# A change to a kernel

A Trainium2 kernel in raw Bass. Each change is traced through the code before it is run; then its result is given, and at the end why.

## The inputs

From the reference program:

~~~python
D_MODEL = 1024
BATCH = 1
SEQ = 256
DEPTH = 1
GRID_W = 64
Q_BLOCK = 128
ROPE_THETA = 10000.0
EPS = 1e-6
H_A = 8
QK_NOPE = 64
QK_ROPE = 32
V_DIM_A = 64
Q_LORA = 256
KV_LORA = 128
H_B = 8
KV_B = 2
HD_B = 64
D_FF = 4 * D_MODEL
PLE_DIM = 256
IN_SPLITS = [Q_LORA, KV_LORA + QK_ROPE, H_B * HD_B, KV_B * HD_B, KV_B * HD_B, D_MODEL, D_MODEL]
D_IN = sum(IN_SPLITS)
DEPTH_2 = 2
BLOCK_Q = 128
D_FF_2 = 2816
GLA_HEADS = 4
GLA_DK = 64
GLA_DV = 128
GLA_GATE_RANK = 16
GLA_GATE_NORMALIZER = 16.0
GLA_CHUNK = 64
FOX_HEADS = 8
FOX_DH = 64
DSA_HEADS = 16
DSA_DH = 64
DSA_LATENT = 256
IDX_HEADS = 8
IDX_DIM = 64
TOPK_MAX = 256
T5_BUCKETS = 32
T5_MAX_DIST = 128
N_EVEN = (DEPTH_2 + 1) // 2
N_ODD = DEPTH_2 // 2
EVEN_SIZES = (GLA_HEADS * GLA_DK, GLA_HEADS * GLA_DK, GLA_HEADS * GLA_DV, GLA_HEADS * GLA_DV, GLA_GATE_RANK,
              FOX_HEADS * FOX_DH, FOX_HEADS * FOX_DH, FOX_HEADS * FOX_DH, FOX_HEADS)
D_IN_EVEN = sum(EVEN_SIZES)
D_IN_ODD = sum(ODD_SIZES)
def setup_inputs(seed=0):
    out = dict(first_inputs(seed))
    for name, value in second_inputs(seed + 1).items():
        if name != "x":
            out[name + "_2"] = value
    return out
def setup_inputs(seed=0):
    import zlib
    import numpy as np
    out = dict(_drawn_inputs(seed))
    spreads = {}
    factors = {'g_mix': 3.051,
     'g_qa': 4.685,
     'g_kva': 3.415,
     'g_qn': 5.531,
     'g_kn': 4.638,
     'g_ple': 3.424,
     'gla_b_gate_2': 4.844,
     'gla_norm_g_2': 3.801,
     'mla_kv_norm_g_2': 7.814,
     'final_norm_g_2': 2.722}
    for name, (base, spread) in spreads.items():
        noise = np.random.default_rng([zlib.crc32(name.encode()), seed]).standard_normal(out[name].shape)
        drawn = base * np.exp(spread * noise) if base else spread * noise
        out[name] = __import__('jax').numpy.asarray(drawn.astype(out[name].dtype))
    for name, factor in factors.items():
        out[name] = (out[name] * factor).astype(out[name].dtype)
    return out
~~~

## The kernel

This version passes the check below. Parts that the changes do not touch are left out, as marked.

~~~python
from contextlib import ExitStack
import concourse.bass as bass
from concourse import mybir
import numpy as np
F = mybir.dt.float32
R = mybir.dt.float32r
ACT = mybir.ActivationFunctionType
ALU = mybir.AluOpType
AX = mybir.AxisListType
S = 256
D = 1024
CW = 2048
NRAW = 3
NHL = 4
EPS = 1e-6
NEG = -1e30
GONE = -3e38
H2 = 2816
def plan():
    out = []
    def cols(tag, w, k, c0, n, kts=None):
        out.append((tag, [(w, 128 * t, c0, n) for t in (kts or range(k))]))
# ... lines 23 to 28 stand in the diff
    cols("wqb", "w_qb", 2, 0, 768)
    cols("wkvb", "w_kvb", 1, 0, 1024)
    for g in range(8):
        cols(f"gate{g}", "w_in", 8, 1184 + 256 * g, 256)
# ... lines 33 to 56 stand in the diff
    for g in range(2):
        cols(f"go{g}", "even_in", 8, 1024 + 256 * g, 256)
    cols("qg", "even_in", 8, 0, 256)
    cols("kg", "even_in", 8, 256, 256)
    for n, c0 in (("qf", 1552), ("kf", 2064)):
# ... lines 62 to 69 stand in the diff
    cols("kwi", "odd_in", 8, 1792, 72)
    for g in range(2):
        cols(f"qi{g}", "odd_in", 8, 1280 + 256 * g, 256)
    for g in range(4):
# ... lines 74 to 81 stand in the diff
             cosA=(896, 64), sinA=(960, 64), cosB=(1024, 128), sinB=(1152, 128), hot=(1280, 512), sel=(1792, 1024),
             mhalf=(2816, 16))
NCONST = 2832
GAIN = dict(g_mix=(0, 8), g_qa=(8, 2), g_kva=(10, 1), g_mlp=(11, 8), g_ple=(19, 8), n00=(27, 8), n01=(35, 8),
            n02=(43, 8), n10=(51, 8), n11=(59, 8), n12=(67, 8), g_gla=(75, 1), g_ckv=(76, 2))
NGAIN = 78
def constants():
# ... lines 89 to 96 left out
    put("ident", np.eye(128))
    put("tri", le)
    put("ones", np.ones((128, 128)))
# ... lines 100 to 111 left out
    def tok(a):
# ... lines 113 to 127 left out
class Lane:
    def __init__(self, sem):
        self.sem, self.n, self.q, self.seen = sem, 0, [], {}
    def add(self, fn, after, mark=True):
        waits = []
        todo = list(after)
        while todo:
# ... lines 135 to 137 left out
            elif w is not None and self.seen.get(w[0].name, 0) < w[1]:
                self.seen[w[0].name] = w[1]
                waits.append(w)
        self.q.append((waits, fn, self.sem if mark else None, 1))
        if mark:
            self.n += 1
            return (self.sem, self.n)
        return None
    def dma(self, out, in_, sem, value, after):
        self.add(lambda e: e.dma_start(out, in_), after, mark=False)
        waits, fn, _, _ = self.q.pop()
        self.q.append((waits, fn, sem, 16))
        return (sem, value)
    def play(self, eng):
        for waits, fn, sem, by in self.q:
# ... lines 153 to 155 left out
            if sem is not None:
                ins.then_inc(sem, by)
def program(nc, W, XIN, PT_IN, CST, GNS, GQK, GFIN, GFIN2, GLAG, FOXB, T5, OUT):
    P = plan()
    with ExitStack() as ctx:
        def sb(name, shape, dt=F):
            return ctx.enter_context(nc.sbuf_tensor(name, shape, dt))
        def sem(name):
            return ctx.enter_context(nc.semaphore(name))
        ps = [ctx.enter_context(nc.psum_tensor(f"ps{i}", [128, 512], F)) for i in range(8)]
        raw = sb("raw", [128, NRAW, CW])
        whi = sb("whi", [128, NHL, CW], R)
        wlo = sb("wlo", [128, NHL, CW], R)
        X = sb("X", [128, 2, D])
        xn = sb("xn", [128, 2, D])
        xnf = xn[:, :, :].rearrange("p t d -> p (t d)")
        hh = sb("hh", [128, 8, S], R)
        hl = sb("hl", [128, 8, S], R)
        cst = sb("cst", [128, NCONST])
        gns = sb("gns", [128, NGAIN])
        pbuf = sb("pbuf", [128, 3, 512])
        ptb = sb("ptb", [128, 2, 512])
# ... lines 178 to 183 stand in the diff
        scratch = nc.dram_tensor("t5_rows", [16, 512], F, kind="Internal")
        PE, AC, VE, PO, SP = [Lane(sem(n)) for n in ("s_pe", "s_act", "s_dve", "s_pool", "s_sp")]
        s_raw = [sem(f"s_raw{i}") for i in range(NRAW)]
        s_in = sem("s_in")
        s_x = sem("s_x")
        s_misc = sem("s_misc")
        s_t5w = sem("s_t5w")
        s_bias = [sem(f"s_bias{i}") for i in range(3)]
        s_gf = sem("s_gf")
        s_out = sem("s_out")
        def C(name, rows=128):
            o, n = CONST[name]
            return cst[0:rows, o:o + n]
        def G(name):
            o, n = GAIN[name]
            return gns[:, o:o + n]
        def far(o, n):
            return fa[:, o:o + n]
        def rar(o, n):
            return ra[:, o:o + n]
        def vcopy(o, i, *w):
            return VE.add(lambda e: e.tensor_copy(o, i), w)
        def vtt(o, a, b, op, *w):
            return VE.add(lambda e: e.tensor_tensor(o, a, b, op), w)
        def vts(o, a, s1, s2, op0, op1, *w):
            if s2 is None:
                return VE.add(lambda e: e.tensor_scalar(o, a, s1, None, op0), w)
            return VE.add(lambda e: e.tensor_scalar(o, a, s1, s2, op0, op1), w)
        def vstt(o, a, s, b, op0, op1, *w):
            return VE.add(lambda e: e.scalar_tensor_tensor(out=o, in0=a, scalar=s, in1=b, op0=op0, op1=op1), w)
# ... lines 214 to 219 left out
        def act(o, i, f, *w, scale=1.0, bias=None, accum=None):
            if bias is None and accum is None:
                return AC.add(lambda e: e.activation(o, i, f, scale=scale), w)
            if accum is None:
                return AC.add(lambda e: e.activation(o, i, f, bias=bias, scale=scale), w)
            if bias is None:
                return AC.add(lambda e: e.activation(o, i, f, scale=scale, accum_out=accum), w)
            return AC.add(lambda e: e.activation(o, i, f, bias=bias, scale=scale, accum_out=accum), w)
        def ppow(o, a, n, *w):
            ex = C("mhalf")[:, 0:1].to_broadcast([128, n])
            return PO.add(lambda e: e.tensor_tensor(o, a, ex, ALU.pow), w)
        def mm(o, l, r, first, last, *w, mark=False):
            return PE.add(lambda e: e.matmul(o, l, r, start=first, stop=last, skip_group_check=True), w, mark)
        def tp(o, i, *w, mark=False):
            n = i.shape[0]
            ident = C("ident")[0:n, 0:n]
            return PE.add(lambda e: e.transpose(o, i, ident), w, mark)
        free = {b: [] for b in range(8)}
        def all_now():
            return [(l.sem, l.n) for l in (PE, AC, VE, PO) if l.n]
        loaded, ready, used = {}, {}, {}
        width = [sum(n for *_, n in pieces) for _, pieces in P]
        def load(i):
            if i < len(P):
                k = i % NRAW
                loaded[i] = SP.dma(raw[:, k, 0:width[i]], W[i, :, 0:width[i]], s_raw[k], 16 * (i // NRAW + 1),
                                   [ready.get(i - NRAW)])
        def split(i):
            if i < len(P):
                r, h, l = (a[:, i % n, 0:width[i]] for a, n in ((raw, NRAW), (whi, NHL), (wlo, NHL)))
                t = act(h, r, ACT.Copy, loaded[i], used.get(i - NHL))
                ready[i] = vtt(l, r, h.bitcast(F), ALU.subtract, t)
                load(i + NRAW)
        at = [0]
        def take(tag):
            i = at[0]
# ... lines 256 to 264 stand in the diff
            return mm(o, ll, rh, False, last, mark=mark)
        def gemm_b(tag, xh, xl, nk, wd, outs, *w):
            i = take(tag)
            s = i % NHL
            w = (ready[i],) + w
            for f, o in enumerate(outs):
                for k in range(nk):
                    c = k * wd + f * 128
                    t = mm3(o, whi[:, s, c:c + 128], wlo[:, s, c:c + 128], xh[:, k, :], xl[:, k, :],
                            k == 0, k == nk - 1, *w, mark=(f == len(outs) - 1 and k == nk - 1))
                    w = ()
            done(i, t)
            return t
        def gemm_a(tag, xh, xl, ks, wd, outs, first, last, *w):
            i = take(tag)
            s = i % NHL
            w = (ready[i],) + w
            for n, k in enumerate(ks):
                for t in range(2):
                    tk = slice(128 * t, 128 * t + 128)
                    for c, o in enumerate(outs[t]):
                        a = n * wd + c * 512
                        b = min(a + 512, (n + 1) * wd)
                        tok = mm3(o, xh[:, k, tk], xl[:, k, tk], whi[:, s, a:b], wlo[:, s, a:b],
                                  first and n == 0, last and n == len(ks) - 1, *w,
                                  mark=(n == len(ks) - 1 and t == 1 and c == len(outs[t]) - 1))
                        w = ()
            done(i, tok)
            return tok
        def wide_a(tag, xh, xl, banks, *w):
            outs = [[ps[b][:, :]] for b in banks]
            gemm_a(tag + ".0", xh, xl, range(4), 512, outs, True, False, *w, [free[b] for b in banks])
            return gemm_a(tag + ".1", xh, xl, range(4, 8), 512, outs, False, True)
        def norm_stat(src, d, junk, o, *w):
            ss = [act(junk(t), src(t), ACT.Square, *w, accum=st[:, t:t + 1]) for t in range(2)]
            m = vts(st[:, 2:4], st[:, 0:2], 1.0 / d, EPS, ALU.mult, ALU.add, *ss)
            return ppow(o, st[:, 2:4], 2, m)
        def norm_t(src, d, gain, oh, ol, *w, banks=(0, 1, 2, 3)):
            nk = d // 128
            r = norm_stat(src, d, lambda t: xn[:, t, 0:d], st[:, 4:6], *w)
            y = [vts(xn[:, t, 0:d], src(t), st[:, 4 + t:5 + t], None, ALU.mult, None, r) for t in range(2)]
            toks = []
            for k0 in range(0, nk, 2):
                b = banks[(k0 // 2) % len(banks)]
                kk = range(k0, min(k0 + 2, nk))
                for k in kk:
                    for t in range(2):
                        c = (k - k0) * 256 + t * 128
                        tr = tp(ps[b][:, c:c + 128], xn[:, t, k * 128:(k + 1) * 128], y, free[b],
                                mark=(k == kk[-1] and t == 1))
                hs = [act(oh[:, k, :], ps[b][:, (k - k0) * 256:(k - k0 + 1) * 256], ACT.Copy, tr, *w,
                          scale=gain[:, k:k + 1]) for k in kk]
                for k in kk:
                    lo = vstt(ol[:, k, :], ps[b][:, (k - k0) * 256:(k - k0 + 1) * 256], gain[:, k:k + 1],
                              oh[:, k, :].bitcast(F), ALU.mult, ALU.subtract, hs, *w)
# ... lines 320 to 335 stand in the diff
            off = (0, 128) if causal else (0, 256)
            kl = (128, 256) if causal else (256, 256)
            tot = off[1] + kl[1]
            s1, s2, p3, pt, pv, ex, pair = {}, {}, {}, {}, {}, {}, {}
            outs = []
            def scores(h):
                hd = heads[h]
                b = h % 3
                for t in range(2):
                    o = ps[b][:, off[t]:off[t] + kl[t]]
                    more = hd.get("more")
                    s1[h] = mm(o, hd["q"](t), hd["k"](kl[t]), True, more is None, *w, free[b],
                               mark=(t == 1 and more is None))
                    if more is not None:
                        s1[h] = mm(o, more(t)[0], more(t)[1], False, True, mark=(t == 1))
            def soft(h):
                hd = heads[h]
                b = h % 3
                sl = h % 3
                if hd.get("ev") is not None:
                    src = stt[:, h % 2, 0:tot]
                    e = hd["ev"](ps[b], src, s1[h], ex.get(h - 2))
                    free[b] = [e]
                else:
                    src = ps[b][:, 0:tot]
                    e = s1[h]
                c = 16 + 6 * (h % 8)
                nm, sm, rs = st[:, c:c + 2], st[:, c + 2:c + 4], st[:, c + 4:c + 6]
# ... lines 364 to 411 left out
        SPX = AC.dma(X[:, :, :], XIN.rearrange("(t p) d -> p t d", p=128), s_x, 16, [])
# ... lines 413 to 417 left out
        IN = (s_in, k)
# ... lines 419 to 422 left out
        n1 = norm_t(lambda t: X[:, t, :], D, G("g_mix"), hh, hl, SPX, IN)
# ... lines 424 to 437 left out
        for c, bs in ((0, (4, 5)), (1, (6, 7))):
# ... lines 439 to 443 left out
        t0 = gemm_a("z2", hh, hl, range(8), 160, [[ps[0][:, 0:160]], [ps[1][:, 0:160]]], True, True, free[0], free[1])
# ... lines 445 to 449 left out
        nck = norm_t(lambda t: z[:, t, 256:384], 128, G("g_kva"), ckh, ckl, zt, (PE.sem, PE.n), banks=(3,))
        outs = [[ps[4][:, :], ps[5][:, 0:256]], [ps[6][:, :], ps[7][:, 0:256]]]
        t0 = gemm_a("wqb", cqh, cql, range(2), 768, outs, True, True, ncq, [free[b] for b in (4, 5, 6, 7)])
# ... lines 453 to 517 left out
        free[0] = [y]
# ... lines 519 to 529 left out
        sq = tmp[:, 0:1280].rearrange("p (t c) -> p t c", t=2)
        toks = []
# ... lines 532 to 575 left out
        free[3] = [y]
# ... lines 577 to 590 left out
        now = all_now()
# ... lines 592 to 599 left out
        mt = []
        ma = far(4096, 2048).rearrange("p (s c) -> p s c", s=4)
        last_g = (PE.sem, PE.n)
        for c in range(2):
            toks = []
            for n, nm in enumerate(("oa", "ob")):
                i = take(f"{nm}{c}")
                s = i % NHL
                for f in range(4):
                    b = (4, 5)[f // 2] if n == 0 else (6, 7)[f // 2]
                    for k in range(4):
                        a = k * 512 + f * 128
                        t0 = mm3(ps[b][:, 256 * (f % 2):256 * (f % 2) + 256], whi[:, s, a:a + 128], wlo[:, s, a:a + 128],
                                 oh[:, 4 * n + k, :], ol[:, 4 * n + k, :], k == 0, k == 3, ready[i], at1, free[b],
                                 mark=(k == 3 and f % 2 == 1))
                    if f % 2:
                        toks.append(t0)
                done(i, t0)
            for f2 in range(2):
                fs = 4 * c + 2 * f2
                m1, m2 = ma[:, 2 * f2, :], ma[:, 2 * f2 + 1, :]
                a = vtt(m1, ps[4 + f2][:, :], sg[:, fs:fs + 2, :].rearrange("p a b -> p (a b)"), ALU.mult, toks[f2], gt, now, mt)
                b = vtt(m2, ps[6 + f2][:, :], sg[:, 8 + fs:10 + fs, :].rearrange("p a b -> p (a b)"), ALU.mult, toks[2 + f2])
                free[4 + f2], free[6 + f2] = [a], [b]
                a = vtt(m1, m1, m2, ALU.add, a, b)
# ... lines 625 to 710 stand in the diff
        glT = fa[0:17, 48:304]
        gk = far(304, 512).rearrange("p (t c) -> p t c", t=2)
        ga, ge = far(816, 512), far(1328, 512)
        lf = far(1840, 16).rearrange("p (t c) -> p t c", t=2)
        la, lb = far(1856, 16), far(1872, 16)
        vg = far(1888, 1024).rearrange("p (t c) -> p t c", t=2)
        go = far(2912, 1024)
# ... lines 718 to 727 left out
        nFT = fa[0:8, 10592:10848]
        Ft = far(10848, 16).rearrange("p (t c) -> p t c", t=2)
        mh = rar(0, 2048).rearrange("p (k c) -> p k c", k=8)
        ml = rar(2048, 2048).rearrange("p (k c) -> p k c", k=8)
        t0 = gemm_a("small", hh, hl, range(8), 24, [[ps[0][:, 0:24]], [ps[1][:, 0:24]]], True, True, nm, free[0], free[1])
# ... lines 733 to 741 left out
        free[2] = [g1]
        for t in range(2):
            t0 = mm(ps[3][:, 256 * t:256 * t + 256], glT[:, 128 * t:128 * t + 128], gw[:, :], True, True, g1, IN, free[3],
                    mark=(t == 1))
# ... lines 746 to 752 left out
        free[3] = [lg]
# ... lines 754 to 756 left out
        t0 = wide_a("vg", hh, hl, (4, 5))
# ... lines 758 to 772 left out
        free[2] = [y]
# ... lines 774 to 779 left out
        t0 = gemm_b("qg", hh, hl, 8, 256, [ps[0][:, 0:256], ps[0][:, 256:512]], free[0])
        yq = vstt(qd.rearrange("p r c -> p (r c)"), ps[0][:, :], 0.125, eG.rearrange("p r c -> p (r c)"),
                  ALU.mult, ALU.mult, t0, e1)
        free[0] = [yq]
        t0 = gemm_b("kg", hh, hl, 8, 256, [ps[1][:, 0:256], ps[1][:, 256:512]], free[1])
        yk = vtt(kdc.rearrange("p r c -> p (r c)"), ps[1][:, :], enG.rearrange("p r c -> p (r c)"), ALU.mult, t0, e2)
        ye = vtt(ke.rearrange("p r c -> p (r c)"), ps[1][:, :], eE.rearrange("p r c -> p (r c)"), ALU.mult, e3)
        free[1] = [ye]
        mm(ps[3][0:8, 0:256], lf[:, 0, :], cst[:, CONST["tri"][0]:CONST["tri"][0] + 256], True, False, lff, free[3])
        t0 = mm(ps[3][0:8, 128:256], lf[:, 1, :], C("tri"), False, True, mark=True)
        yf = vts(nFT, ps[3][0:8, 0:256], -1.0, None, ALU.mult, None, t0)
        free[3] = [yf]
        mm(ps[3][:, 0:8], C("tri"), lf[:, 0, :], True, True, free[3])
        mm(ps[3][:, 8:16], C("ones"), lf[:, 0, :], True, False)
        t0 = mm(ps[3][:, 8:16], C("tri"), lf[:, 1, :], False, True, mark=True)
        yF = vcopy(Ft, ps[3][:, 0:16].rearrange("p (t c) -> p t c", t=2), t0)
        free[3] = [yF]
# ... lines 797 to 805 left out
        ya = []
# ... lines 807 to 816 left out
        free[6] = [y]
# ... lines 818 to 830 left out
        gm = []
        og, ov = xnf[:, 0:1024].rearrange("p (s c) -> p s c", s=2), xnf[:, 1024:2048].rearrange("p (s c) -> p s c", s=2)
# ... lines 833 to 859 left out
        now = all_now()
# ... lines 861 to 863 left out
        ft = [now]
        for n, (nme, dst, sc) in enumerate((("qf", qf, 0.125), ("kf", kf, 1.0))):
            for g in range(2):
                b = 2 * n + g
                t0 = gemm_b(f"{nme}{g}", hh, hl, 8, 256, [ps[b][:, 0:256], ps[b][:, 256:512]], free[b])
                y = act(dst[:, 2 * g:2 * g + 2, :], ps[b][:, :].rearrange("p (h c) -> p h c", h=2), ACT.Copy, t0, now,
                        scale=sc)
                free[b] = [y]
                ft.append(y)
        t0 = wide_a("vf", hh, hl, (4, 5))
        for t in range(2):
            y = act(vf[:, t, :], ps[4 + t][:, :], ACT.Copy, t0, now)
            free[4 + t] = [y]
            ft.append(y)
        cm = C("cm")
        def head_f(h):
            lo = 64 * (h % 2)
            def ev(bank, src, t, w):
                vstt(src[:, 0:128], bank[:, 0:128], Ft[:, 0, h:h + 1], cm[:, 128:256], ALU.add, ALU.add, t, w)
                return vstt(src[:, 128:384], bank[:, 128:384], Ft[:, 1, h:h + 1], cm, ALU.add, ALU.add)
            return dict(q=lambda t: qf[lo:lo + 64, h // 2, 128 * t:128 * t + 128],
                        k=lambda n: kf[lo:lo + 64, h // 2, 0:n],
# ... lines 886 to 896 stand in the diff
        kT = far(2048, 2048).rearrange("p (k c) -> p k c", k=8)
        vv = far(4096, 2048).rearrange("p (t c) -> p t c", t=2)
        ck = far(6144, 512).rearrange("p (t c) -> p t c", t=2)
        qiT = far(6656, 1024).rearrange("p (k c) -> p k c", k=4)
        kiT = far(7680, 256)
        ki = far(7936, 256).rearrange("p (t c) -> p t c", t=2)
        wi = far(8192, 16).rearrange("p (t c) -> p t c", t=2)
# ... lines 904 to 907 left out
        top = [st[:, 200 + 8 * t:208 + 8 * t] for t in range(2)]
        bring = far(9360, 768).rearrange("p (s c) -> p s c", s=3)
        bsum = far(10128, 1152).rearrange("p (s c) -> p s c", s=3)
        t0 = mm(ps[0][0:16, :], t5s[:, :], C("hot", 32), True, True, IN, free[0], mark=True)
        y = vcopy(fa[0:16, 10592:11104], ps[0][0:16, :], t0, now)
        free[0] = [y]
        t5w = PO.dma(scratch.ap(), fa[0:16, 10592:11104], s_t5w, 16, [y])
        t0 = gemm_a("ckv", hh, hl, range(8), 256, [[ps[1][:, 0:256]], [ps[2][:, 0:256]]], True, True, nm, free[1], free[2])
        cy = []
        for t in range(2):
            y = act(ck[:, t, :], ps[1 + t][:, 0:256], ACT.Copy, t0, now)
            free[1 + t] = [y]
            cy.append(y)
        t0 = gemm_a("kwi", hh, hl, range(8), 72, [[ps[3][:, 0:72]], [ps[0][:, 0:72]]], True, True, free[3], free[0])
# ... lines 922 to 929 left out
        for g in range(2):
            t0 = gemm_b(f"qi{g}", hh, hl, 8, 256, [ps[1 + g][:, 0:256], ps[1 + g][:, 256:512]], free[1 + g])
            y = act(qiT[:, 2 * g:2 * g + 2, :], ps[1 + g][:, :].rearrange("p (h c) -> p h c", h=2), ACT.Copy, t0, now,
                    scale=0.125)
# ... lines 934 to 938 left out
        free[3] = [y]
# ... lines 940 to 944 left out
        av, rt = None, {}
# ... lines 946 to 999 left out
        t0 = gemm_a("uv", ch, cl, range(2), 1024, accs, True, True, [free[b] for b in range(4)])
# ... lines 1001 to 1009 left out
        def bias_load(h):
            k = h % 3
            src = bass.AP(sapp.tensor, 512 * h + 128, [[1, 128], [1, 256]])
            tk = PO.dma(bring[:, k, :], src, s_bias[k], 16 * (h // 3 + 1), [t5w, ba.get(h - 3), mk, uvt])
            for t in range(2):
# ... lines 1015 to 1017 left out
                ba[h] = PO.add(lambda e, o=o, back=back, m_=m_: e.tensor_tensor(o, back, m_, ALU.add),
                               [tk, mk, bu.get(h - 3)])
        def head_d(h):
            lo = 64 * (h % 2)
            def ev(bank, src, t, w):
                bu[h] = vtt(src, bank[:, 0:384], bsum[:, h % 3, :], ALU.add, t, w, ba[h])
                if h + 3 < 16:
                    bias_load(h + 3)
                return bu[h]
            return dict(q=lambda t: qT[lo:lo + 64, h // 2, 128 * t:128 * t + 128],
                        k=lambda n: kT[lo:lo + 64, h // 2, 0:n],
                        v=lambda k: vv[:, k, 64 * h:64 * h + 64], ev=ev)
# ... lines 1030 to 1044 stand in the diff
        def _(e):
            SP.play(e)
            e.wait_ge(*out)
            e.wait_ge(*t5w)
        @block.tensor
        def _(e):
            PE.play(e)
        @block.scalar
# ... lines 1053 to 1058 left out
        def _(e):
            PO.play(e)
def layout(inputs):
    a = {k: np.asarray(v) for k, v in inputs.items()}
    w = {n: a[n][0] for n in ("w_in", "w_qb", "w_kvb", "w_oa", "w_ob", "w_o", "w_up", "w_down", "w_ple_gate", "w_ple")}
    for layer in range(2):
        for half in range(2):
            w[f"ffn_in{layer}{half}"] = a["ffn_w_in_2"][layer, half]
            w[f"ffn_out{layer}{half}"] = a["ffn_w_out_2"][layer, half]
# ... lines 1068 to 1075 left out
        for name, r0, c0, n in pieces:
# ... lines 1077 to 1098 left out
def kernel(**inputs):
# ... lines 1100 to 1103 left out
    args = [nc.dram_tensor(n, a.shape, mybir.dt.from_np(a.dtype), kind="ExternalInput").ap() for n, a in arrays.items()]
    args.append(nc.dram_tensor("out_dram", (S, D), F, kind="ExternalOutput").ap())
# ... lines 1106 to 1108 left out
~~~

## The check

Each version is built for the chip and then run in the instruction-level simulator with its race detector on. The run must end, and the outputs must be finite and agree with the reference within bounds. A version can fail by a data race, a semaphore race, a deadlock, NaN or inf, wrong values, a read of memory that it has not written, or a refusal by the build. The simulator fills memory that was never written with NaN and refuses most reads of bytes that still belong to an earlier tile.

## Change 1, to the kernel above

~~~diff
--- before.py
+++ after.py
@@ -23,6 +23,18 @@
     def wide(tag, w, c0):
         for part in range(2):
             cols(f"{tag}.{part}", w, 8, c0, 512, range(4 * part, 4 * part + 4))
+    def halves(*tags):
+        for part in range(2):
+            for tag, w, c0 in tags:
+                cols(f"{tag}.{part}", w, 8, c0, 512, range(4 * part, 4 * part + 4))
+    def grouped(n, ups, tag, w):
+        for g in range(n):
+            for u, src, c0 in ups:
+                cols(f"{u}{g}", src, 8, c0 + 256 * g, 256)
+            if 1 <= g < n - 2:
+                cols(f"{tag}{g - 1}", w, 0, 0, 1024, (2 * g - 2, 2 * g - 1))
+        for g in range(n - 3, n):
+            cols(f"{tag}{g}", w, 0, 0, 1024, (2 * g, 2 * g + 1))
     wide("z0", "w_in", 0)
     wide("z1", "w_in", 512)
     cols("z2", "w_in", 8, 1024, 160)
@@ -33,24 +45,16 @@
     for c in range(2):
         cols(f"oa{c}", "w_oa", 4, 512 * c, 512)
         cols(f"ob{c}", "w_ob", 4, 512 * c, 512)
-    wide("o0", "w_o", 0)
-    wide("o1", "w_o", 512)
-    for g in range(17):
-        if g < 16:
-            cols(f"up{g}", "w_up", 8, 256 * g, 256)
-        if g >= 1:
-            cols(f"dn{g - 1}", "w_down", 0, 0, 1024, (2 * g - 2, 2 * g - 1))
+    halves(("o0", "w_o", 0), ("o1", "w_o", 512))
+    grouped(16, [("up", "w_up", 0)], "dn", "w_down")
+    cols("pg0.0", "w_ple_gate", 0, 0, 512, range(4))
+    cols("pg1.0", "w_ple_gate", 0, 512, 512, range(4))
+    cols("pg0.1", "w_ple_gate", 0, 0, 512, range(4, 8))
     cols("ple", "w_ple", 2, 0, 1024)
-    wide("pg0", "w_ple_gate", 0)
-    wide("pg1", "w_ple_gate", 512)
+    cols("pg1.1", "w_ple_gate", 0, 512, 512, range(4, 8))
     def ffn(layer, half):
         a, b = f"ffn_in{layer}{half}", f"ffn_out{layer}{half}"
-        for g in range(12):
-            if g < 11:
-                cols(f"fa{layer}{half}.{g}", a, 8, 256 * g, 256)
-                cols(f"fb{layer}{half}.{g}", a, 8, H2 + 256 * g, 256)
-            if g >= 1:
-                cols(f"fd{layer}{half}.{g - 1}", b, 0, 0, 1024, (2 * g - 2, 2 * g - 1))
+        grouped(11, [(f"fa{layer}{half}.", a, 0), (f"fb{layer}{half}.", a, H2)], f"fd{layer}{half}.", b)
     ffn(0, 0)
     out.append(("small", [("even_in", 128 * t, c, n) for t in range(8) for c, n in ((1536, 16), (3088, 8))]))
     wide("vg", "even_in", 512)
@@ -62,8 +66,7 @@
         for g in range(2):
             cols(f"{n}{g}", "even_in", 8, c0 + 256 * g, 256)
     wide("vf", "even_in", 2576)
-    wide("eo0", "even_out", 0)
-    wide("eo1", "even_out", 512)
+    halves(("eo0", "even_out", 0), ("eo1", "even_out", 512))
     ffn(0, 1)
     ffn(1, 0)
     cols("ckv", "odd_in", 8, 1024, 256)
@@ -74,8 +77,7 @@
         cols(f"q{g}", "odd_in", 8, 256 * g, 256)
     cols("uk", "w_ukT", 2, 0, 1024)
     cols("uv", "w_uv", 2, 0, 1024)
-    wide("oo0", "odd_out", 0)
-    wide("oo1", "odd_out", 512)
+    halves(("oo0", "odd_out", 0), ("oo1", "odd_out", 512))
     ffn(1, 1)
     return out
 CONST = dict(ident=(0, 128), tri=(128, 128), ones=(256, 128), tri64=(384, 128), m64=(512, 128), cm=(640, 256),
@@ -178,6 +180,7 @@
         ra = sb("ra", [128, 4096], R)
         fa = sb("fa", [128, 11456])
         st = sb("st", [128, 256])
+        rbb = sb("rbb", [128, 2, 256])
         gw = sb("gw", [17, 256])
         fb8 = sb("fb8", [128, 8])
         t5s = sb("t5s", [32, 16])
@@ -256,9 +259,16 @@
             assert P[i][0] == tag, (P[i][0], tag)
             at[0] += 1
             return i
-        def done(i, tok):
+        held = []
+        def done(i, tok, hold=False):
             used[i] = tok
-            split(i + NHL)
+            if hold:
+                held.append(i + NHL)
+            else:
+                split(i + NHL)
+        def release():
+            while held:
+                split(held.pop(0))
         def mm3(o, lh, ll, rh, rl, first, last, *w, mark=False):
             mm(o, lh, rh, first, False, *w)
             mm(o, lh, rl, False, False)
@@ -320,16 +330,121 @@
                 free[b] = [lo]
                 toks.append(lo)
             return toks
-        def residual(banks, scale, tok):
+        ACC = [[0, 1], [2, 3]]
+        accs = [[ps[b][:, :] for b in r] for r in ACC]
+        joins = [0]
+        junk = {}
+        def add_half(c, scale, tok):
             out = []
             for t in range(2):
-                for c in range(2):
-                    b = banks[t][c]
-                    xs = X[:, t, c * 512:(c + 1) * 512]
-                    r = vstt(xs, ps[b][:, :], scale, xs, ALU.mult, ALU.add, tok)
-                    free[b] = [r]
-                    out.append(r)
+                b = ACC[t][c]
+                xs = X[:, t, c * 512:(c + 1) * 512]
+                r = vstt(xs, ps[b][:, :], scale, xs, ALU.mult, ALU.add, tok)
+                free[b] = [r]
+                out.append(r)
             return out
+        def square_half(q, c, rt):
+            out = []
+            for t in range(2):
+                sl = slice(c * 512, (c + 1) * 512)
+                junk[t, c] = act(xn[:, t, sl], X[:, t, sl], ACT.Square, rt[t], junk.get((t, c)),
+                                 accum=st[:, q + 2 * c + t:q + 2 * c + t + 1])
+                out.append(junk[t, c])
+            return out
+        def turn_half(c, gain, rt):
+            toks = []
+            for p in range(2):
+                b = ACC[p][c]
+                for k in range(4 * c + 2 * p, 4 * c + 2 * p + 2):
+                    for t in range(2):
+                        o = (k % 2) * 256 + t * 128
+                        tr = tp(ps[b][:, o:o + 128], X[:, t, k * 128:(k + 1) * 128], rt, free[b],
+                                mark=(k % 2 == 1 and t == 1))
+                kk = [(k, ps[b][:, (k % 2) * 256:(k % 2 + 1) * 256]) for k in range(4 * c + 2 * p, 4 * c + 2 * p + 2)]
+                hi = [act(hh[:, k, :], src, ACT.Copy, tr, scale=gain[:, k:k + 1]) for k, src in kk]
+                for k, src in kk:
+                    lo = vstt(hl[:, k, :], src, gain[:, k:k + 1], hh[:, k, :].bitcast(F), ALU.mult, ALU.subtract, hi)
+                    toks.append(lo)
+                free[b] = [lo]
+            return toks
+        def rms_inv(o, q, *w):
+            m = vtt(st[:, q + 4:q + 6], st[:, q:q + 2], st[:, q + 2:q + 4], ALU.add, *w)
+            m = vts(st[:, q + 4:q + 6], st[:, q + 4:q + 6], 1.0 / D, EPS, ALU.mult, ALU.add, m)
+            return ppow(o, st[:, q + 4:q + 6], 2, m)
+        def spread(r, tok, b):
+            dg = [vts(rbb[:, 1, 128 * t:128 * t + 128], C("ident"), r[:, t:t + 1], None, ALU.mult, None, tok,
+                      (PE.sem, PE.n)) for t in range(2)]
+            for t in range(2):
+                y = mm(ps[b][:, 128 * t:128 * t + 128], C("ones"), rbb[:, 1, 128 * t:128 * t + 128], True, True, dg,
+                       free[b], mark=(t == 1))
+            y = act(rbb[:, 0, :], ps[b][:, 0:256], ACT.Copy, y, all_now())
+            free[b] = [y]
+            return y
+        def join(c0, c1, scale, gain):
+            q = 128 + 16 * (joins[0] % 4)
+            joins[0] += 1
+            rt0 = add_half(0, scale, c0())
+            tok = c1[0]()
+            sq = square_half(q, 0, rt0)
+            n0 = turn_half(0, gain, rt0)
+            for f in c1[1:]:
+                tok = f()
+            rt1 = add_half(1, scale, tok)
+            sq += square_half(q, 1, rt1)
+            r = st[:, q + 6:q + 8]
+            rtok = rms_inv(r, q, sq)
+            def second():
+                n1 = turn_half(1, gain, rt1)
+                release()
+                return n1
+            return dict(x=rt0 + rt1, n0=n0, second=second, r=r, rtok=rtok)
+        def proj_halves(tag, xh, xl, *w):
+            for c in range(2):
+                gemm_a(f"{tag}{c}.0", xh, xl, range(4), 512, [[accs[0][c]], [accs[1][c]]], True, False, *w,
+                       [free[ACC[t][c]] for t in range(2)])
+            def c0():
+                return gemm_a(f"{tag}0.1", xh, xl, range(4, 8), 512, [[accs[0][0]], [accs[1][0]]], False, True)
+            i1 = []
+            def c1(ks):
+                def f():
+                    if not i1:
+                        i1.append(take(f"{tag}1.1"))
+                    i = i1[0]
+                    s = i % NHL
+                    for n in ks:
+                        for t in range(2):
+                            tk = slice(128 * t, 128 * t + 128)
+                            tok = mm3(accs[t][1], xh[:, 4 + n, tk], xl[:, 4 + n, tk], whi[:, s, 512 * n:512 * n + 512],
+                                      wlo[:, s, 512 * n:512 * n + 512], False, n == 3, ready[i],
+                                      mark=(n == ks[-1] and t == 1))
+                    if ks[-1] == 3:
+                        done(i, tok, hold=True)
+                    return tok
+                return f
+            return c0, [c1((0, 1)), c1((2, 3))]
+        def b_part(i, ks, outs, first, last, *w):
+            s = i % NHL
+            w = (ready[i],) + w
+            for f, o in enumerate(outs):
+                for k in ks:
+                    c = k * 256 + f * 128
+                    t = mm3(o, whi[:, s, c:c + 128], wlo[:, s, c:c + 128], hh[:, k, :], hl[:, k, :],
+                            first and f == 0 and k == ks[0], last and k == ks[-1], *w,
+                            mark=(f == 1 and k == ks[-1]))
+                    w = ()
+            return t
+        def opening(tags, banks, J):
+            ii = [take(t) for t in tags]
+            o = [[ps[b][:, 0:256], ps[b][:, 256:512]] for b in banks]
+            b_part(ii[0], range(4), o[0], True, False, J["n0"], free[banks[0]])
+            n1 = J["second"]()
+            b_part(ii[1], range(4), o[1], True, False, free[banks[1]])
+            ta = b_part(ii[0], range(4, 8), o[0], False, True, n1)
+            done(ii[0], ta)
+            rbt = spread(J["r"], J["rtok"], 0)
+            tb = b_part(ii[1], range(4, 8), o[1], False, True)
+            done(ii[1], tb)
+            return ta, tb, rbt
         def attention(heads, causal, oh, ol, *w):
             n = len(heads)
             stt = xnf[:, 0:1024].rearrange("p (s c) -> p s c", s=2)
@@ -625,86 +740,179 @@
                 hv = hh[:, fs:fs + 2, :].rearrange("p a b -> p (a b)")
                 b = act(hv, m1, ACT.Copy, a, last_g)
                 mt.append(vtt(hl[:, fs:fs + 2, :].rearrange("p a b -> p (a b)"), m1, hv.bitcast(F), ALU.subtract, b))
-        wide_a("o0", hh, hl, (0, 2), mt)
-        t0 = wide_a("o1", hh, hl, (1, 3))
-        xr = residual([[0, 1], [2, 3]], 1.0, t0)
-        ACC = [[0, 1], [2, 3]]
-        def grouped(n_groups, first, second):
-            for g in range(n_groups + 1):
-                if g < n_groups:
-                    first(g)
-                if g >= 1:
-                    second(g - 1)
-        uh = rar(0, 1024).rearrange("p (s c) -> p s c", s=2)
-        ul = rar(1024, 1024).rearrange("p (s c) -> p s c", s=2)
+        c0, c1 = proj_halves("o", hh, hl, mt)
+        J = join(c0, c1, 1.0, G("g_mlp"))
+        uh = rar(0, 1536).rearrange("p (s c) -> p s c", s=3)
+        ul = rar(1536, 1536).rearrange("p (s c) -> p s c", s=3)
         fr = far(0, 1024).rearrange("p (s c) -> p s c", s=2)
         fu = far(1024, 1024).rearrange("p (s c) -> p s c", s=2)
-        accs = [[ps[b][:, :] for b in r] for r in ACC]
-        nm = norm_t(lambda t: X[:, t, :], D, G("g_mlp"), hh, hl, xr, (PE.sem, PE.n), banks=(4, 5, 6, 7))
-        now = all_now()
+        rbc = rbb[:, 0, :].unsqueeze(1).to_broadcast([128, 2, 256])
         ud, ut = {}, {}
-        def down(tag, g, n_groups):
-            u2 = [uh[:, g % 2, :].rearrange("p (k c) -> p k c", k=2), ul[:, g % 2, :].rearrange("p (k c) -> p k c", k=2)]
-            ud[g] = gemm_a(f"{tag}{g}", u2[0], u2[1], range(2), 1024, accs, g == 0, g == n_groups - 1, ut[g],
-                           [free[b] for b in range(4)])
-        def up1(g):
+        def two(a):
+            return a.rearrange("p (h c) -> p h c", h=2)
+        def u_split(g, y):
+            s, s3 = g % 2, g % 3
+            a = act(uh[:, s3, :], fu[:, s, :], ACT.Copy, y, ud.get(g - 3))
+            ut[g] = vtt(ul[:, s3, :], fu[:, s, :], uh[:, s3, :].bitcast(F), ALU.subtract, a)
+        def down(i, g, cs, first, last):
+            s = i % NHL
+            u2 = [a[:, g % 3, :].rearrange("p (k c) -> p k c", k=2) for a in (uh, ul)]
+            w = (ready[i], ut[g], [free[b] for b in range(4)] if first else None)
+            for k in range(2):
+                for t in range(2):
+                    tk = slice(128 * t, 128 * t + 128)
+                    for c in cs:
+                        a = k * 1024 + c * 512
+                        tok = mm3(accs[t][c], u2[0][:, k, tk], u2[1][:, k, tk], whi[:, s, a:a + 512],
+                                  wlo[:, s, a:a + 512], first and k == 0, last and k == 1, *w,
+                                  mark=(k == 1 and t == 1 and c == cs[-1]))
+                        w = ()
+            ud[g] = tok
+            return tok
+        def layer_body(n, J, open_, up, tag):
+            ud.clear()
+            ut.clear()
+            g0 = open_()
+            for g in range(n):
+                if g >= g0:
+                    up(g)
+                if 1 <= g < n - 2:
+                    i = take(f"{tag}{g - 1}")
+                    done(i, down(i, g - 1, (0, 1), g == 1, False))
+            ii = {}
+            def c0():
+                for g in range(n - 3, n):
+                    ii[g] = take(f"{tag}{g}")
+                    tok = down(ii[g], g, (0,), False, g == n - 1)
+                return tok
+            def c1(g):
+                def f():
+                    tok = down(ii[g], g, (1,), False, g == n - 1)
+                    done(ii[g], tok, hold=(g > n - 3))
+                    return tok
+                return f
+            return c0, [c1(g) for g in range(n - 3, n)]
+        def up1_end(g, t0, now, rbt):
             b = 4 + g % 4
             s = g % 2
-            t0 = gemm_b(f"up{g}", hh, hl, 8, 256, [ps[b][:, 0:256], ps[b][:, 256:512]], nm, free[b])
-            y = act(fr[:, s, :], ps[b][:, :], ACT.Relu, t0, now, ut.get(g - 2))
+            y = vstt(two(fr[:, s, :]), two(ps[b][:, :]), 0.0, rbc, ALU.max, ALU.mult, t0, now, rbt, ut.get(g - 2))
             free[b] = [y]
-            y = vtt(fu[:, s, :], fr[:, s, :], fr[:, s, :], ALU.mult, y)
-            a = act(uh[:, s, :], fu[:, s, :], ACT.Copy, y, ud.get(g - 2))
-            ut[g] = vtt(ul[:, s, :], fu[:, s, :], uh[:, s, :].bitcast(F), ALU.subtract, a)
-        grouped(16, up1, lambda g: down("dn", g, 16))
-        xr = residual(ACC, 1.0, ud[15])
-        nm = norm_t(lambda t: X[:, t, :], D, G("g_ple"), hh, hl, xr, (PE.sem, PE.n), banks=(4, 5, 6, 7))
+            u_split(g, act(fu[:, s, :], fr[:, s, :], ACT.Square, y, ut.get(g - 2)))
+        def mlp(J):
+            now = all_now()
+            rbt = None
+            def open_():
+                nonlocal rbt
+                ta, tb, rbt = opening(("up0", "up1"), (4, 5), J)
+                up1_end(0, ta, now, rbt)
+                up1_end(1, tb, now, rbt)
+                return 2
+            def up(g):
+                b = 4 + g % 4
+                t0 = gemm_b(f"up{g}", hh, hl, 8, 256, [ps[b][:, 0:256], ps[b][:, 256:512]], free[b])
+                up1_end(g, t0, now, rbt)
+            return layer_body(16, J, open_, up, "dn")
+        c0, c1 = mlp(J)
+        J = join(c0, c1, 1.0, G("g_ple"))
         now = all_now()
         pf = far(2048, 512).rearrange("p (k c) -> p k c", k=2)
         pd = PO.dma(pf, PT_IN.rearrange("(k p) c -> p k c", p=128), s_misc, 16, now)
         gf = far(4096, 1024)
         gfd = PO.dma(gf, GFIN.partition_broadcast(128), s_gf, 16, now)
-        ph = rar(0, 512).rearrange("p (k c) -> p k c", k=2)
-        pl = rar(512, 512).rearrange("p (k c) -> p k c", k=2)
+        ph = rar(3072, 512).rearrange("p (k c) -> p k c", k=2)
+        pl = rar(3584, 512).rearrange("p (k c) -> p k c", k=2)
+        gs = far(0, 2048).rearrange("p (t d) -> p t d", t=2)
+        q = 128 + 16 * (joins[0] % 4)
+        joins[0] += 1
+        PG = [[4, 6], [5, 7]]
+        def pg(c, part, *w):
+            o = [[ps[PG[t][c]][:, :]] for t in range(2)]
+            return gemm_a(f"pg{c}.{part}", hh, hl, range(4 * part, 4 * part + 4), 512, o, part == 0, part == 1, *w,
+                          [free[PG[t][c]] for t in range(2)] if part == 0 else None)
+        pg(0, 0, J["n0"])
+        n1 = J["second"]()
         a = act(ph, pf, ACT.Copy, pd)
         pt0 = vtt(pl, pf, ph.bitcast(F), ALU.subtract, a)
+        pg(1, 0)
+        tg = [pg(0, 1, n1)]
         t0 = gemm_a("ple", ph, pl, range(2), 1024, accs, True, True, pt0, [free[b] for b in range(4)])
-        gs = far(0, 2048).rearrange("p (t d) -> p t d", t=2)
-        xr = []
-        for c in range(2):
-            bs = (4, 5) if c == 0 else (6, 7)
-            t1 = wide_a(f"pg{c}", hh, hl, bs, nm)
+        def ple_half(c, tg):
+            out = []
             for t in range(2):
                 sl = slice(512 * c, 512 * c + 512)
-                y = act(gs[:, t, sl], ps[bs[t]][:, :], ACT.Sigmoid, t1, now)
-                free[bs[t]] = [y]
+                y = act(gs[:, t, sl], ps[PG[t][c]][:, :], ACT.Sigmoid, tg, now, J["rtok"], scale=J["r"][:, t:t + 1])
+                free[PG[t][c]] = [y]
                 y = vtt(gs[:, t, sl], ps[ACC[t][c]][:, :], gs[:, t, sl], ALU.mult, y, t0)
                 free[ACC[t][c]] = [y]
-                xr.append(vtt(X[:, t, sl], X[:, t, sl], gs[:, t, sl], ALU.add, y))
-        def final_norm(gd, dst, *w):
-            r = norm_stat(lambda t: X[:, t, :], D, lambda t: xn[:, t, :], st[:, 4:6], *w)
-            return [vstt(dst[:, t, :], X[:, t, :], st[:, 4 + t:5 + t], gf, ALU.mult, ALU.mult, r, gd) for t in range(2)]
-        xr = final_norm(gfd, X, xr)
-        def swiglu(layer, half, gain, *w):
-            nm = norm_t(lambda t: X[:, t, :], D, G(gain), hh, hl, *w, (PE.sem, PE.n), banks=(4, 5, 6, 7))
+                y = vtt(X[:, t, sl], X[:, t, sl], gs[:, t, sl], ALU.add, y, J["x"], n1)
+                junk[t, c] = act(xn[:, t, sl], X[:, t, sl], ACT.Square, y, junk.get((t, c)),
+                                 accum=st[:, q + 2 * c + t:q + 2 * c + t + 1])
+                out.append(vtt(X[:, t, sl], X[:, t, sl], gf[:, sl], ALU.mult, junk[t, c], gfd))
+            return out
+        rt0 = ple_half(0, tg)
+        i = take("pg1.1")
+        s = i % NHL
+        for n in range(4):
+            if n == 2:
+                sq = square_half(q + 8, 0, rt0)
+                n0 = turn_half(0, G("n00"), rt0)
+            for t in range(2):
+                tk = slice(128 * t, 128 * t + 128)
+                tok = mm3(ps[PG[t][1]][:, :], hh[:, 4 + n, tk], hl[:, 4 + n, tk], whi[:, s, 512 * n:512 * n + 512],
+                          wlo[:, s, 512 * n:512 * n + 512], False, n == 3, ready[i], mark=(n == 3 and t == 1))
+        done(i, tok, hold=True)
+        rt1 = ple_half(1, tok)
+        sq += square_half(q + 8, 1, rt1)
+        r1, r12 = st[:, q + 6:q + 8], st[:, q + 14:q + 16]
+        r1t = rms_inv(r1, q, sq)
+        a = vtt(st[:, q + 4:q + 6], r1, r1, ALU.mult, r1t)
+        m = vtt(st[:, q + 12:q + 14], st[:, q + 8:q + 10], st[:, q + 10:q + 12], ALU.add, sq)
+        m = vtt(st[:, q + 12:q + 14], st[:, q + 12:q + 14], st[:, q + 4:q + 6], ALU.mult, a, m)
+        m = vts(st[:, q + 12:q + 14], st[:, q + 12:q + 14], 1.0 / D, EPS, ALU.mult, ALU.add, m)
+        m = ppow(r12, st[:, q + 12:q + 14], 2, m)
+        m = vtt(r12, r12, r1, ALU.mult, m)
+        def second():
+            n1 = turn_half(1, G("n00"), rt1)
+            release()
+            return n1
+        J = dict(n0=n0, second=second, r=r12, rtok=m)
+        def swiglu(layer, half, J):
             now = all_now()
-            ud.clear()
-            ut.clear()
+            rbt = None
+            a, b = f"fa{layer}{half}.", f"fb{layer}{half}."
+            def end_a(g, ta):
+                s = g % 2
+                bk = 4 + 2 * s
+                y = vtt(two(fr[:, s, :]), two(ps[bk][:, :]), rbc, ALU.mult, ta, rbt, now, ut.get(g - 2))
+                free[bk] = [y]
+                return act(fr[:, s, :], fr[:, s, :], ACT.Silu, y)
+            def end_b(g, ya, tb):
+                s = g % 2
+                bk = 5 + 2 * s
+                y = vtt(two(fu[:, s, :]), two(ps[bk][:, :]), rbc, ALU.mult, tb, rbt, now, ut.get(g - 2))
+                free[bk] = [y]
+                u_split(g, vtt(fu[:, s, :], fu[:, s, :], fr[:, s, :], ALU.mult, y, ya))
+            def open_():
+                nonlocal rbt
+                ta, tb, rbt = opening((a + "0", b + "0"), (4, 5), J)
+                end_b(0, end_a(0, ta), tb)
+                return 1
             def up(g):
-                s = g % 2
-                b = 4 + 2 * s
-                o = [[ps[b + j][:, 0:256], ps[b + j][:, 256:512]] for j in range(2)]
-                ta = gemm_b(f"fa{layer}{half}.{g}", hh, hl, 8, 256, o[0], nm, free[b])
-                y = act(fr[:, s, :], ps[b][:, :], ACT.Silu, ta, now, ut.get(g - 2))
-                free[b] = [y]
-                tb = gemm_b(f"fb{layer}{half}.{g}", hh, hl, 8, 256, o[1], free[b + 1])
-                y = vtt(fu[:, s, :], fr[:, s, :], ps[b + 1][:, :], ALU.mult, y, tb)
-                free[b + 1] = [y]
-                a = act(uh[:, s, :], fu[:, s, :], ACT.Copy, y, ud.get(g - 2))
-                ut[g] = vtt(ul[:, s, :], fu[:, s, :], uh[:, s, :].bitcast(F), ALU.subtract, a)
-            grouped(11, up, lambda g: down(f"fd{layer}{half}.", g, 11))
-            return residual(ACC, 0.5, ud[10])
-        xr = swiglu(0, 0, "n00", xr)
+                bk = 4 + 2 * (g % 2)
+                o = [[ps[bk + j][:, 0:256], ps[bk + j][:, 256:512]] for j in range(2)]
+                ya = end_a(g, gemm_b(f"{a}{g}", hh, hl, 8, 256, o[0], free[bk]))
+                end_b(g, ya, gemm_b(f"{b}{g}", hh, hl, 8, 256, o[1], free[bk + 1]))
+            return layer_body(11, J, open_, up, f"fd{layer}{half}.")
+        c0, c1 = swiglu(0, 0, J)
+        xs = [vts(X[:, t, :], X[:, t, :], r1[:, t:t + 1], None, ALU.mult, None, (PE.sem, PE.n), sq) for t in range(2)]
+        def plain_join(c0, c1, scale, *w):
+            xr = add_half(0, scale, [c0(), *w])
+            for f in c1:
+                tok = f()
+            xr += add_half(1, scale, tok)
+            release()
+            return xr
+        xr = plain_join(c0, c1, 0.5, xs)
         nm = norm_t(lambda t: X[:, t, :], D, G("n01"), hh, hl, xr, (PE.sem, PE.n), banks=(4, 5, 6, 7))
         now = all_now()
         sm_ = far(0, 48).rearrange("p (t c) -> p t c", t=2)
@@ -886,11 +1094,12 @@
                         v=lambda k: vf[:, k, 64 * h:64 * h + 64],
                         more=lambda t: (C("sel", 8)[:, 128 * h:128 * h + 128], nFT[:, 0:128 + 128 * t]), ev=ev)
         at2 = attention([head_f(h) for h in range(8)], True, lambda j: mh[:, 4 + j, :], lambda j: ml[:, 4 + j, :], ft)
-        wide_a("eo0", mh, ml, (0, 2), gm, at2)
-        t0 = wide_a("eo1", mh, ml, (1, 3))
-        xr = residual(ACC, 1.0, t0)
-        xr = swiglu(0, 1, "n02", xr)
-        xr = swiglu(1, 0, "n10", xr)
+        c0, c1 = proj_halves("eo", mh, ml, gm, at2)
+        J = join(c0, c1, 1.0, G("n02"))
+        c0, c1 = swiglu(0, 1, J)
+        J = join(c0, c1, 0.5, G("n10"))
+        c0, c1 = swiglu(1, 0, J)
+        xr = plain_join(c0, c1, 0.5)
         nm = norm_t(lambda t: X[:, t, :], D, G("n11"), hh, hl, xr, (PE.sem, PE.n), banks=(4, 5, 6, 7))
         now = all_now()
         qT = far(0, 2048).rearrange("p (k c) -> p k c", k=8)
@@ -1030,15 +1239,23 @@
         for h in range(3):
             bias_load(h)
         at3 = attention([head_d(h) for h in range(16)], True, lambda j: mh[:, j, :], lambda j: ml[:, j, :], dt, uvt)
-        wide_a("oo0", mh, ml, (0, 2), at3)
-        t0 = wide_a("oo1", mh, ml, (1, 3))
-        xr = residual(ACC, 1.0, t0)
-        now = all_now()
-        xr = swiglu(1, 1, "n12", xr)
-        now = all_now()
-        gfd = PO.dma(gf, GFIN2.partition_broadcast(128), s_gf, 32, now)
-        xr = final_norm(gfd, X, xr)
-        out = SP.dma(OUT.rearrange("(t p) d -> p t d", p=128), X[:, :, :], s_out, 16, xr)
+        c0, c1 = proj_halves("oo", mh, ml, at3)
+        J = join(c0, c1, 1.0, G("n12"))
+        c0, c1 = swiglu(1, 1, J)
+        gfd = PO.dma(gf, GFIN2.partition_broadcast(128), s_gf, 32, all_now())
+        q = 128 + 16 * (joins[0] % 4)
+        rt0 = add_half(0, 0.5, c0())
+        sq = square_half(q, 0, rt0)
+        for f in c1:
+            tok = f()
+        rt1 = add_half(1, 0.5, tok)
+        sq += square_half(q, 1, rt1)
+        r = st[:, q + 6:q + 8]
+        rt = rms_inv(r, q, sq)
+        ov = OUT.rearrange("(t p) d -> p t d", p=128)
+        for t in range(2):
+            y = vstt(X[:, t, :], X[:, t, :], r[:, t:t + 1], gf, ALU.mult, ALU.mult, rt, gfd)
+            out = SP.dma(ov[:, t, :], X[:, t, :], s_out, 16 * t + 16, [y])
         assert at[0] == len(P)
         block = ctx.enter_context(nc.Block())
         @block.sync
~~~

### Trace

1. The hunks in the diff's order.
 - Plan: `halves` and a new `grouped` reorder the weight tiles. Down tiles lag by one and the last three come after all ups. The gate order becomes pg0.0, pg1.0, pg0.1, ple, pg1.1.
 - SBUF: `rbb` [128,2,256] is new.
 - `done(..., hold)` and `release` defer `split`.
 - Helpers: `add_half`, `square_half`, `turn_half`, `rms_inv`, `spread`, `join`, `proj_halves`, `b_part`, `opening`. They touch banks 0-3, 4 and 5, st columns 128-191, xn, X, hh/hl.
 - Body: u buffers grow to three slots; `down`, `layer_body`, `mlp`, the PLE block, `swiglu` and `plain_join` are rewritten.
 - Even layer, odd layer and tail: the calls change, and the output goes out as two DMAs on s_out.

2. Does the plan order equal the `take` order? For n=16, the plan is up0, up1, dn0, up2, dn1, ..., up13, dn12, up14, up15, dn13, dn14, dn15. `opening` takes up0 and up1 and `open_` returns 2. The loop at g=1 takes dn0, at g=13 takes up13 and dn12, and at g=14 and 15 only ups. `c0` takes dn13..15. For n=11, the opening takes fa0 and fb0, g=1 takes fa1, fb1, fd0, and the last down in the loop is fd7 at g=8. `proj_halves` takes o0.0, o1.0, o0.1, o1.1, as `halves` writes them. The PLE block takes its five in order. Each tile is 2048 columns at most. Closed.

3. Does a held split leave a tile unready or swap the ring? Let dn15 be x. `c0` takes x-2, x-1, x before any is done; split(x) comes from done(x-4), which is dn12, already emitted. dn13 splits x+2 at once, and held becomes [x+3, x+4]. In the PLE block `pg(0, 0)` is x+1 and its done calls split(x+5) before `release` has split x+3. Is `loaded[x+5]` there? load(x+5) was issued in split(x+2), so yes. It then issues load(x+8), which waits `ready[x+5]`. `release` follows with split(x+3), whose load came from split(x), and load(x+6). pg1.0 then splits x+6. Each raw slot has its own semaphore, and the loads on one slot stay chained by `ready.get(i - NRAW)`. SP takes x+8 before x+6, but x+8 depends only on pg0.0 and earlier loads, so no cycle. Every other wait names a token already emitted in program order, so the in-order queues cannot lock. At the tail the held indices exceed len(P) and `split` does nothing.

4. `b_part` starts only with `first and f == 0 and k == ks[0]`. Is the second half's group right? The Trainium skill's PSUM page states that a start clears the bits over the whole bank for the quadrants written, and a later write without it overwrites where the bit is clear. Columns 256:512 therefore overwrite at k=0 and add for k=1..7. No other start hits bank 4 or 5 before the k=4..7 parts: `second` uses banks 1 and 3, `spread` bank 0. Closed.

5. `turn_half` rewrites hh. In the join after "o", hh is also the projection's operand. By `n0 = turn_half(0, ...)` PE has been issued o0.0, o1.0, o0.1 and k=4,5 of o1.1; what remains reads k=6,7 only. The overwrite of k=0..3 waits on `tr`, and the TensorE page states that matmuls complete in program order. hh 4..7 is rewritten after c1 ends. Banks: c=0 uses 0 and 2, freed by `add_half`, while PE accumulates in 1 and 3. ACT reads first and VE waits `hi`, so no two engines share a bank. Closed.

6. `uh[:, s3, :]` with `ud.get(g - 3)`: at g=15 this needs ud[12], emitted at g=13; at g=14, ud[11], emitted at g=12. The last three slots 13%3=1, 2, 0 stay distinct while `c0` and `c1` read them. Size 3*512 twice is 3072 and ph/pl fill 3072..4095 of ra's 4096. fr and fu wait `ut.get(g - 2)`, which follows both the ACT copy and the VE subtract. Across layers `ud.clear()` drops history, but the first write follows `now`. Closed.

7. `rbb`: diag(r) is written by VE after `rtok` and the current PE count, so the earlier spread's reads are over. ones.T @ diag gives r per token column on every partition. Plane 0 is rewritten after `all_now()`, which covers VE reads of the last layer; its readers wait `rbt`. The broadcast [128,2,256] matches `two(ps)`. The VE operands are one PSUM and one SBUF, legal by the one-PSUM-input rule. Relu and squaring of r*u equals the old form since r is positive; Silu receives the scaled value. Closed.

8. The deferred norm after the PLE block: X becomes x*gf without r1. Its sum of squares times r1*r1 over D gives the variance of the normalized value, and r12*r1 is the right scale on the transposed X. The residual needs X*r1: `xs` waits the PE count, by which all transposes have been issued, and `sq`; `plain_join` adds after it. `ple_half` rewrites X under `n1` and, through the sigmoid's `J["rtok"]`, after the join's squares read X. Its own square finishes before the gf multiply through `junk`. Values agree.

9. st columns: q is 128, 144, 160, 176, wrapping; the PLE block uses up to q+15=175. r1 at 166 is read by `xs` before any reuse. Printed users elsewhere are 4-5, 16-63 and 200-215. Does the xn scratch race? Each square waits `junk` for the same engine and a VE token that follows earlier users through PE; `norm_t` after `plain_join` waits xr, after `sq`. Some lines using st and xn are left out and are not judged.

10. Removed waits: `nm` on the ups is replaced by `J["n0"]` and n1 on PE, in queue order before every later up. `pg(1, 0)` reads k=0..3 and follows n0; `pg(0, 1, n1)` covers the rest. gf's second load waits `all_now()` and is the next use of s_gf, 32.

11. Space per partition: raw 24576, whi+wlo 65536, X+xn 16384, hh+hl 16384, cst 11328, gns 312, pbuf 6144, ptb 4096, ra 16384, fa 45824, st 1024, rbb 2048, gw 1024, fb8+t5s 96. The sum is 211160 against about 208 KiB in the SBUF page; about 1,700 remain.

12. Output: two DMAs raise s_out, and the only wait is for 32, the full total, so a partial mix cannot meet it. Each waits its own final VE write, which follows `rt` and so both squares.

13. Nothing fails in the printed lines. The riskiest new access is the rewrite of hh 0..3 during the unfinished projection, closed by the `tr` wait and the k=6,7 reads that remain. Residual doubts are the narrow space margin and unseen users of st. The forecast is a pass.

Verdict before the run: it passes the check (chance of passing: 85 in 100).

### Result

The version passed the check.

## Why change 1 passed

A near version failed with a data race:

~~~text
PsumBankConflict: PSUM bank conflict (core 0): DVE READ(ps0) and the earlier Activation READ(ps0) both use PSUM bank 0, partitions 0-31, and nothing orders them: the earlier instruction is Activation instruction #137 and engine DVE is only synchronized with Activation instructions through #136.
Prior Instruction I-10438 : ACT Activation out=[dt.float32r@hh_set+256:[[2048, 128], [1, 256]]] in=[dt.float32@ps0_set+256:[[512, 128], [1, 256]], 0, dt.float32@gns_set+12:[[78, 128], [1, 1]], 0] func=ActivationFunctionType.Copy  update:S[s_act]++1
[cut]
~~~

From that version to this one:

~~~diff
--- before.py
+++ after.py
@@ -361,7 +361,7 @@
                         tr = tp(ps[b][:, o:o + 128], X[:, t, k * 128:(k + 1) * 128], rt, free[b],
                                 mark=(k % 2 == 1 and t == 1))
-                for k in range(4 * c + 2 * p, 4 * c + 2 * p + 2):
-                    src = ps[b][:, (k % 2) * 256:(k % 2 + 1) * 256]
-                    hi = act(hh[:, k, :], src, ACT.Copy, tr, scale=gain[:, k:k + 1])
+                kk = [(k, ps[b][:, (k % 2) * 256:(k % 2 + 1) * 256]) for k in range(4 * c + 2 * p, 4 * c + 2 * p + 2)]
+                hi = [act(hh[:, k, :], src, ACT.Copy, tr, scale=gain[:, k:k + 1]) for k, src in kk]
+                for k, src in kk:
                     lo = vstt(hl[:, k, :], src, gain[:, k:k + 1], hh[:, k, :].bitcast(F), ALU.mult, ALU.subtract, hi)
                     toks.append(lo)
~~~

The easiest place to break is `turn_half`. Its `ps[b][:, (k % 2) * 256:(k % 2 + 1) * 256]` puts two k blocks into one bank, and both ScalarE and VectorE read them.

The near version issued each k's ACT copy and then its `vstt`, which waited only for that copy. The next k's ACT read of the same bank was left unordered with it. The message fits the first join: the output `hh_set+256` is k=1, and `gns_set+12` is `g_mlp` column 11 plus 1. VectorE was ordered only through Activation #136, while #137 was reading ps0. The VectorE read's columns are cut, so it was likely k=0's.

Here `hi = [act(...) for k, src in kk]` issues both copies first and every `vstt` waits for the list, so both reads have finished. The next TensorE write into that bank, a matmul of `spread`, `down` or `ple`, waits for `free[b] = [lo]`, the last VectorE read.

The message supplies the checker's rule. The Trainium skill's PSUM page agrees: two engines on one bank and quadrant collide, even for ScalarE and VectorE reads of disjoint columns. The reuse of `hh` and of plane 0 of `rbb` is ordered by `tr`, `J["n0"]`, `n1` and `all_now()`. On a chip, neither version was run.

The trace in hindsight. The forecast was right. Step 5 touched the place: "ACT reads first and VE waits `hi`" is about the lines that separate the two versions, though it passed over the fact that `hi` here holds both copies.

Step 3 is false in "done(x-4), which is dn12": with dn15 at x, the order dn12, up14, up15, dn13, dn14, dn15 makes x-4 up14 and dn12 x-5. The load chain still holds. Step 9 is false in "Printed users elsewhere are 4-5, 16-63 and 200-215": `norm_stat` also uses st columns 0-3, so the first range is 0-5, still clear of 128-191.

The pass settles the space margin and, for this check, the unseen users of st that step 9 left open.

To carry over. When two blocks share one PSUM bank and quadrant and two engines evacuate it, check that the second engine's first read waits for the first engine's reads of every block in that bank, not just its own block's, or that the first engine's remaining reads wait for it.
